# A change to a kernel

A Trainium2 kernel in Tile. Each change is traced through the code before it is run; then its result is given, and at the end why.

## The inputs

From the reference program:

~~~python
D_MODEL = 1024
BATCH = 1
SEQ = 256
DEPTH = 2
GRID_W = 64
ROPE_THETA = 10000.0
Q_BLOCK = 128
EPS = 1e-6
GQA_HEADS = 8
GQA_KV_HEADS = 2
GQA_GROUP = GQA_HEADS // GQA_KV_HEADS
GQA_HEAD_DIM = D_MODEL // 16
GQA_Q_W = GQA_HEADS * GQA_HEAD_DIM
GQA_KV_W = GQA_KV_HEADS * GQA_HEAD_DIM
MLA_HEADS = 8
MLA_NOPE_DIM = D_MODEL // 16
MLA_ROPE_DIM = D_MODEL // 32
MLA_V_DIM = D_MODEL // 16
MLA_QK_DIM = MLA_NOPE_DIM + MLA_ROPE_DIM
MLA_Q_RANK = (3 * D_MODEL) // 8
MLA_KV_RANK = D_MODEL // 4
MLA_OUT_W = MLA_HEADS * MLA_V_DIM
D_FF = 4 * D_MODEL
SPLIT_SIZES = (GQA_Q_W, GQA_KV_W, GQA_KV_W, MLA_Q_RANK, MLA_KV_RANK, MLA_ROPE_DIM, 2 * D_MODEL)
IN_W = sum(SPLIT_SIZES)
SPLIT_POINTS = [int(v) for v in np.cumsum(SPLIT_SIZES)[:-1]]
CHUNK = 64
RET_HEADS = 4
RET_DK = 64
RET_DV = 64
RET_THETA = 10000.0
DIFF_HEADS = 4
DIFF_DK = 64
DIFF_DV = 2 * DIFF_DK
ROPE_THETA_2 = 500000.0
ROPE_DIMS = DIFF_DK // 4
GLA_HEADS = 4
GLA_DK = 32
GLA_DV = 64
GLA_RANK = 16
N_GROUPS = 8
def setup_inputs(seed=0):
    out = dict(first_inputs(seed))
    for name, value in second_inputs(seed + 1).items():
        if name != "x":
            out[name + "_2"] = value
    return out
def setup_inputs(seed=0):
    import zlib
    import numpy as np
    out = dict(_drawn_inputs(seed))
    spreads = {}
    factors = {'b_mod_2': 2.992,
     'norm1_g_2': 8.0,
     'norm2_g_2': 5.113,
     'ret_norm_g_2': 8.0,
     'diff_q_g_2': 8.0,
     'diff_k_g_2': 8.0,
     'lam_q1_2': 8.0,
     'lam_k1_2': 8.0,
     'lam_q2_2': 8.0,
     'lam_k2_2': 8.0,
     'diff_sub_g_2': 8.0,
     'gla_w_a2_2': 3.653,
     'gla_b_a_2': 8.0,
     'gla_norm_g_2': 8.0,
     'router_b_2': 3.259}
    for name, (base, spread) in spreads.items():
        noise = np.random.default_rng([zlib.crc32(name.encode()), seed]).standard_normal(out[name].shape)
        drawn = base * np.exp(spread * noise) if base else spread * noise
        out[name] = jnp.asarray(drawn.astype(out[name].dtype))
    for name, factor in factors.items():
        out[name] = (out[name] * factor).astype(out[name].dtype)
    return out
~~~

## The kernel

This version passes the check below. Parts that the changes do not touch are left out, as marked.

~~~python
import math
from contextlib import ExitStack
import numpy as np
import concourse.bass as bass
import concourse.tile as tile
from concourse import mybir
from concourse._compat import with_exitstack
F = mybir.dt.float32
R = mybir.dt.float32r
BF = mybir.dt.bfloat16
I32 = mybir.dt.int32
U8 = mybir.dt.uint8
AF = mybir.ActivationFunctionType
OP = mybir.AluOpType
AX = mybir.AxisListType
PSUM = bass.MemoryType.PSUM
# ... lines 17 to 41 left out
    row = np.repeat(np.arange(rows, dtype=np.float32), 64)
# ... lines 43 to 53 left out
def constants():
# ... lines 55 to 80 left out
        same = (i[:, None] // blk) == (i[None, :] // blk)
# ... lines 82 to 88 left out
    hm = (i[:, None] // 32) == np.arange(4)[None, :]
    b2.add("hmask", hm)
# ... lines 91 to 97 left out
    m8 = _f32(np.stack(masks, 1)).reshape(128, -1)
    return np.concatenate(b.parts, 1), np.concatenate(b2.parts, 1), m8, b.cols, b2.cols
# ... lines 100 to 116 left out
def build(ctx, tc, I, out, cols, cols2, dbg=None):
# ... lines 118 to 125 left out
    def bank():
        return ps.tile([128, 512], F, name="bank", tag="bank", bufs=8)
    def mm(o, a, b, start, stop=False):
        pe.matmul(o, a, b, start=start, stop=stop, skip_group_check=True)
    def warm(n):
        p = bank()
        for _ in range(n):
# ... lines 133 to 135 left out
    def t2(shape=(128, 512), dt=F, name="t2"):
        return wk.tile(list(shape), dt, name=name, tag="t2", bufs=NT2)
# ... lines 138 to 143 left out
    tiles, when = {}, {}
# ... lines 145 to 147 left out
    both = []
    def pump():
        while st["issued"] < len(stream) and st["live"] + max(st["work"], st["reserve"]) < NSLOT:
# ... lines 151 to 154 left out
            if split == "turns":
                both.append((t, src))
                if len(both) == 2:
                    for ks, c in [(slice(a, a + TK), slice(0, n)) for a in range(0, k, TK)] if k == 8 else [
                            (slice(0, k), slice(0, 512)), *[(slice(a, a + KQ), slice(512, n)) for a in range(0, k, KQ)]]:
# ... lines 160 to 169 left out
    def done(name):
        tiles.pop(name)
# ... lines 172 to 189 left out
    def drain():
        while pieces:
            pieces.pop(0)()
    gt = {}
    def plan():
        late = []
        for name, _, k, n, split in stream:
# ... lines 197 to 201 left out
            elif split and split != "turns":
                for kk, c0, c1 in split:
                    grans.append((name, kk, c0, c1))
    def ahead(limit):
        while gst["next"] < min(limit, len(grans)):
# ... lines 207 to 213 left out
            act.activation(hi[:, :n], src, AF.Copy)
# ... lines 215 to 220 left out
    def low_part():
        if low:
            a, b, c, _ = low.pop(0)
            dve.tensor_tensor(a, b, c, op=OP.subtract)
    def gran(name, kk, c0):
# ... lines 226 to 231 left out
        if pieces:
            pieces.pop(0)()
            if not st["ffn"]:
                return gt.pop(i)
# ... lines 236 to 240 left out
        return gt.pop(i)
# ... lines 242 to 251 left out
    def chan_part(name, kk, c0, c1, bh, bl, k, banks, start, stop):
        wh, wl = gran(name, kk, c0)
        for c in range((c1 - c0) // 128):
            o = banks[c // 2][:, (c % 2) * 256:(c % 2) * 256 + 256]
            s = start and c % 2 == 0
            sl = slice(c * 128, (c + 1) * 128)
# ... lines 258 to 311 left out
    def turn_mod(back):
        for l in range(DEPTH):
# ... lines 314 to 319 left out
            act.activation(row, p[:16, :128], AF.Copy)
# ... lines 321 to 343 left out
    def rstd(ss, n, late=False):
# ... lines 345 to 354 left out
        for _ in range(3):
# ... lines 356 to 359 left out
    def diag(col, eng=None):
        d = wk.tile([128, 128], F, name="dg", tag="dg", bufs=6)
        (eng or dve).tensor_scalar(d, ident, col, None, op0=OP.mult)
        return d
    def to_pair(hi, lo, src, scale=None):
        if scale is None:
            act.activation(hi, src, AF.Copy)
            dve.tensor_tensor(lo, src, hi.bitcast(F), op=OP.subtract)
        else:
            act.activation(hi, src, AF.Copy, scale=scale)
            dve.scalar_tensor_tensor(lo, src, scale, hi.bitcast(F), op0=OP.mult, op1=OP.subtract)
    def norm_t(*a, **kw):
        for _ in norm_steps(*a, **kw):
            pass
    def norm_steps(src, dg, n, hi, lo, A, B=None):
        for k0 in range(0, n, 2):
# ... lines 376 to 395 left out
            for k, h in hs:
                act.activation(hi[:, k], h, AF.Copy)
                (pool if k % 2 else dve).tensor_tensor(lo[:, k], h, hi[:, k].bitcast(F), op=OP.subtract)
            yield
    def x_stats(steps=False):
# ... lines 401 to 408 left out
        if steps:
# ... lines 410 to 415 left out
    def x_hat(dst):
        r = x_stats()
        ahead(gst["use"] + NSPLIT)
        for h in range(2):
            for t in range(2):
                sl = slice(h * 512, (h + 1) * 512)
                if t:
                    dve.tensor_scalar(dst[:, t, sl], x[:, t, sl], r[:, t:t + 1], None, op0=OP.mult)
                else:
                    act.activation(dst[:, t, sl], x[:, t, sl], AF.Copy, scale=r[:, t:t + 1])
# ... lines 426 to 430 left out
        row = wk.tile([128, 256], F, name="trow", tag="brow", bufs=1)
        dve.tensor_copy(row, p[:, :256])
        return row
    def bcast_row(col):
        r = wk.tile([128, D], F, name="brow", tag="brow", bufs=1)
        for h in range(2):
# ... lines 437 to 440 left out
            if h:
                act.activation(r[:, 512:], p, AF.Copy)
# ... lines 443 to 445 left out
    class Post:
# ... lines 447 to 455 left out
        def add(self, sq=None):
# ... lines 457 to 463 left out
            for h in range(2):
                for t in range(2):
                    sl = slice(h * 512, (h + 1) * 512)
                    dve.scalar_tensor_tensor(x[:, t, sl], self.ag[h, t], r[:, t:t + 1], x[:, t, sl], op0=OP.mult, op1=OP.add)
    def next_norm(steps, n=2):
        for _ in range(n):
            next(steps)
        def before(k):
            if 1 <= k <= 4 - n:
                next(steps)
# ... lines 474 to 476 left out
    def mod_tail(keep=0):
        while len(mod_late) > keep:
            l, s, acc = mod_late.pop(0)
# ... lines 480 to 483 left out
    def mod_ops():
        while True:
# ... lines 486 to 490 left out
            l, s = mod_q.pop(0)
# ... lines 492 to 562 left out
    def soft_norm(P, su):
# ... lines 564 to 566 left out
        act.activation(P[:, 1], P[:, 1], AF.Copy, scale=r[:, 1:2])
        return P
    def attention(n, qk, heads_of, pair, vsrc, fill):
        Sb, PD, PT, full_, PS, cnt = {}, {}, {}, [], {}, {}
        for i in range(n + 4):
            if i < n:
                Sb[i] = qk(i)
            for h in full_:
                s = t2((128, 2, 256), name="PTs")
                src = PT.pop(h).rearrange("p (k q) -> p k q", k=2)
                if (h + h // 4) % 2:
                    act.activation(s, src, AF.Copy)
# ... lines 579 to 583 left out
            if 0 <= i - 1 < n:
                PD[i - 1] = soft(Sb.pop(i - 1))
            if 0 <= i - 2 < n:
                PD[i - 2] = soft_norm(*PD[i - 2])
            fill(i)
            for h in sorted(PS):
                if h % 2 == 0 and h + 1 in PS:
# ... lines 591 to 594 left out
                    PS.pop(h), PS.pop(h + 1)
# ... lines 596 to 599 left out
            P = PD.pop(u)
            for j, (h, t) in enumerate(heads_of(u)):
# ... lines 602 to 610 left out
    def first_layer(l):
# ... lines 612 to 618 left out
        if l == 0:
            stats.pop(0)()
        before = next_norm(norm_steps(x_chunk, None, 8, uh, ul, V(l, "pre_mix_g") if l else put_col(st["first"])), 2 if l else 1)
# ... lines 622 to 633 left out
        for i, a, b in IN_TILES:
            if i == 0:
                CT = slot("CT", [128, 2, 5, 256], R)
            o = [bank() for _ in range(2)]
# ... lines 638 to 653 left out
            for t in range(2):
                act.activation(Z[:, t, a:b], o[t][:, :b - a], AF.Copy, scale=rx[0][:, t:t + 1])
# ... lines 656 to 669 left out
        def rope_a():
# ... lines 671 to 675 left out
            for _ in range(ROPE_WAIT):
# ... lines 677 to 706 left out
        ok = [[bank() for _ in range(2)] for _ in range(2)]
# ... lines 708 to 712 left out
        for t in range(2):
            for h in range(2):
                kv = ok[t][h].rearrange("p (h e) -> p h e", e=128)
                act.activation(kb4[:, t, h * 4:h * 4 + 4, 0:64], kv[:, :, 0:64], AF.Copy, scale=r4[:, 2 + t:3 + t])
                act.activation(vb4[:, t, h * 4:h * 4 + 4, :], kv[:, :, 64:128], AF.Copy, scale=r4[:, 2 + t:3 + t])
        oq = [[bank() for _ in range(2)] for _ in range(2)]
# ... lines 719 to 723 left out
        for t in range(2):
            for h in range(2):
                act.activation(qb[:, t, h * 384:(h + 1) * 384], oq[t][h][:, :384], AF.Copy, scale=r4[:, t:t + 1])
# ... lines 727 to 750 left out
        def gate(g):
            o = [bank() for _ in range(2)]
# ... lines 753 to 769 left out
        for _ in gate(0):
            pass
        last = gate(1)
        for _ in range(6):
            next(last)
        for _ in ra_:
# ... lines 776 to 780 left out
        for t in range(2):
# ... lines 782 to 784 left out
            act.activation(qT[:, :, t * 128:(t + 1) * 128], p.rearrange("p (a q) -> p a q", a=4), AF.Copy, scale=0.125)
# ... lines 786 to 790 left out
        for _ in last:
# ... lines 792 to 797 left out
        def lat_t(h):
# ... lines 799 to 804 left out
            if h % 2:
                act.activation(A2[h][:96], src, AF.Copy)
            else:
                dve.tensor_copy(A2[h][:96], src)
        def scores(u):
# ... lines 810 to 813 left out
            else:
                a = A2.pop(u - 8)
# ... lines 816 to 822 left out
        def beside():
# ... lines 824 to 827 left out
            for g in range(2):
                o = [bank() for _ in range(2)]
# ... lines 830 to 848 left out
        def fill(i):
            if FILL_MOD[0] < i < FILL_MOD[1]:
                next(mod_gen)
            for _ in range(BESIDE[i]):
                next(bs_)
# ... lines 854 to 857 left out
        attention(16, scores, heads_of, lambda h: (Y[:, h // 8 * 2, h % 8 // 2], Y[:, h // 8 * 2 + 1, h % 8 // 2]), vsrc, fill)
# ... lines 859 to 861 left out
        for g in range(2):
# ... lines 863 to 866 left out
            def merge(o, c):
# ... lines 868 to 871 left out
                return [lambda: dve.scalar_tensor_tensor(tb, G[:, 8 + c:10 + c], 1.0, o, op0=OP.add, op1=OP.mult),
                        lambda: pool.tensor_tensor(tb, TA[:, c:c + 2], tb, op=OP.add),
                        lambda: act.activation(hi, tb, AF.Copy, scale=0.5), low]
# ... lines 875 to 877 left out
        for _ in range(2):
            pieces.pop(0)()
# ... lines 880 to 903 left out
        before = next_norm(norm_steps(x_chunk, None, 8, uh, ul, V(l, "pre_ffn_g")))
        H = slot("H", [128, 2, 2, 4, 256], R)
        def up(j):
            nm = "up%d_%d" % (l, j)
            o = [bank() for _ in range(2)]
# ... lines 909 to 913 left out
            def evac(b):
                hh = t2(name="hh")
                hi, lo = (H[:, j % 2, q, b * 2:b * 2 + 2] for q in range(2))
                return [lambda: act.activation(hh, o[b], AF.Relu), lambda: act.activation(hh, hh, AF.Square),
                        lambda: act.activation(hi, hh, AF.Copy),
# ... lines 919 to 931 left out
        acc = [[bank() for _ in range(2)] for _ in range(2)]
# ... lines 933 to 963 left out
    BD_DVE = (0, 1, 3, 5)
# ... lines 965 to 968 left out
    def tables():
# ... lines 970 to 1007 left out
        for ct, sn, a, w in ((cosR, sinR, 0, 32), (cosD, sinD, 32, 8)):
            for h in range(2):
                dve.tensor_copy(ct[:, :, h * w:(h + 1) * w], k3[:, :, a:a + w])
                dve.tensor_scalar(sn[:, :, h * w:(h + 1) * w], u3[:, :, a:a + w], 1.0 if h else -1.0, None, op0=OP.mult)
                yield
        for l in range(DEPTH):
            li = 0.8 - 0.6 * math.exp(-0.3 * l)
            pr, sm, ex = t2((128, 2, 64), name="pr"), small(2), small(2)
            for i, (a, b) in enumerate((("lam_q1_2", "lam_k1_2"), ("lam_q2_2", "lam_k2_2"))):
                dve.tensor_tensor(pr[:, i], RW(l, a), RW(l, b), op=OP.mult)
            dve.tensor_reduce(sm, pr, axis=AX.X, op=OP.add)
            act.activation(ex, sm, AF.Exp)
            dve.tensor_tensor(neglam[l], ex[:, 1:2], ex[:, 0:1], op=OP.subtract)
            dve.tensor_scalar(neglam[l], neglam[l], -li, None, op0=OP.add)
            yield
            dve.tensor_scalar(gsub[l], RW(l, "diff_sub_g_2"), 1.0 - li, None, op0=OP.mult)
            for nm in ("ret_norm_g_2", "gla_norm_g_2"):
                dve.tensor_scalar(RW(l, nm), RW(l, nm), 0.5, None, op0=OP.mult)
    def stream_second(l):
        w = kp(I["w_in_2"][l])
        add("H%d" % l, w[:, :, 3072:3344], 8, 272, full(8, 272))
        add("G%d" % l, w[:, :, 2560:3072], 8, 512, full(8, 512))
        for nm, a in (("D1", 1024), ("D2", 1536), ("D3", 2048), ("R1", 0), ("R2", 512)):
            add("%s_%d" % (nm, l), w[:, :, a:a + 512], 8, 512, full(8, 512))
        for h in range(2):
            add("out%d_%d" % (l, h), kp(I["w_out_2"][l])[:, :, h * 512:(h + 1) * 512], 8, 512, "out")
        for i in range(NE // 2):
            for nm, src, k, n in (("g", I["w_gate_2"], 8, 512), ("u", I["w_up_2"], 8, 512), ("d", I["w_down_2"], 4, 1024)):
                for e in (2 * i, 2 * i + 1):
                    rows = "o (k p) n -> p (o k) n" if nm == "d" and i == NE // 2 - 1 else "o (p k) n -> p (o k) n"
                    def of(e=e, nm=nm, src=src, rows=rows):
                        if e < FIXED:
                            return src[l, e:e + 1].rearrange(rows, p=128)
                        if nm == "g":
                            who[l, e] = nc.sync.value_load(listed[l][0][0:1, e - FIXED:e - FIXED + 1], min_val=0, max_val=NE - 1)
                        return src[l, bass.ds(who[l, e], 1)].rearrange(rows, p=128)
                    add("e%s%d_%d" % (nm, l, e), of, k, n, "turns" if nm in TURNS and i == NE // 2 - 1 else None)
    listed, who = {}, {}
    def head_norm(src, g, e, gate, dest, over=None):
        y, hold = t2((128, g, e), name="y"), {}
        def squares():
            sq, ss = t2((128, g * e), name="sq"), small(g)
            act.activation(sq, src, AF.Square)
            dve.tensor_reduce(ss, sq.rearrange("p (g e) -> p g e", e=e), axis=AX.X, op=OP.add)
            if over is None:
                hold["r"] = rstd(ss, e)
                return
            ee, r = small(g), small(g)
            pool.tensor_tensor(ee, over, over, op=OP.mult)
            pool.tensor_scalar(ee, ee, EPS, None, op0=OP.mult)
            pool.tensor_scalar(r, ss, 1.0 / e, None, op0=OP.mult)
            pool.tensor_tensor(r, r, ee, op=OP.add)
            pool.tensor_tensor(r, r, mhalf[:, :g], op=OP.pow)
            hold["r"] = r
        def norm():
            dve.tensor_tensor(y, src.rearrange("p (g e) -> p g e", e=e), hold["r"][:, :, None].to_broadcast([128, g, e]), op=OP.mult)
        def gated():
            if len(gate.shape) == 2:
                dve.tensor_tensor(dest, y.rearrange("p (t g) e -> p t (g e)", t=2), gate.rearrange("p (t c) -> p t c", t=2), op=OP.mult)
            else:
                dve.tensor_tensor(dest.rearrange("p t (g e) -> p t g e", e=e), y.rearrange("p (t g) e -> p t g e", t=2), gate, op=OP.mult)
        return [squares, norm, gated]
    def silu_gate(src, gain, dest):
        th = t2((128, 512), name="th")
        def second():
            dve.scalar_tensor_tensor(th, th, 1.0, src, op0=OP.add, op1=OP.mult)
            pool.tensor_tensor(dest.rearrange("p (g e) -> p g e", e=64), th.rearrange("p (g e) -> p g e", e=64),
                               gain[:, None, :].to_broadcast([128, 8, 64]), op=OP.mult)
        return [lambda: act.activation(th, src, AF.Tanh, scale=0.5), second]
    def second_mix(l):
        reserve(6)
        ms = lambda i: modc[l][:, i * 8:i * 8 + 8]
        c2 = slot("c2", [128, C2W + 224 + 1536 + 128])
        act.dma_start(c2[:, :C2W], I["cst2"])
        m8 = c2[:, C2W:C2W + 224].bitcast(U8)[:, :7 * 128].rearrange("p (v s) -> p v s", v=7)
        def K2(name):
            a, b = cols2[name]
            return c2[:, a:b]
        decay = K2("decay").rearrange("p (h t) -> p h t", h=4)
        GB = slot("GB", [128, 4096])
# ... lines 1088 to 1094 stand in the diff
        QK = DA[:, 0:2048].rearrange("p (s t e) -> p s t e", s=2, t=2)
        dv = DA[:, 2048:3072].rearrange("p (t e) -> p t e", t=2)
        dqT = DA[:, 3072:4096].rearrange("p (h q) -> p h q", h=4)
        a1 = small(8)
        dve.scalar_tensor_tensor(a1, ms(1), 1.0, V(l, "norm1_g_2"), op0=OP.add, op1=OP.mult)
        HT = slot("HT", [128, 2, 8, 256], R)
        hh, hl = HT[:, 0], HT[:, 1]
        before = next_norm(norm_steps(x_hat(DA[:, :2048].rearrange("p (t e) -> p t e", t=2)), None, 8, hh, hl, a1, ms(0)))
        oa, ob = bank(), bank()
        for k in range(8):
            before(k)
            wh, wl = gran("H%d" % l, k, 0)
            mm(oa[:, :256], wh[:, 0:128], hh[:, k], k == 0)
            mm(oa[:, :256], wh[:, 0:128], hl[:, k], False)
            mm(oa[:, :256], wl[:, 0:128], hh[:, k], False, k == 7)
            for t in range(2):
                q = slice(t * 128, (t + 1) * 128)
                mm3(ob[:, t * 256:(t + 1) * 256], hh[:, k, q], hl[:, k, q], wh[:, 16:272], wl[:, 16:272], k == 0 and t == 0, k == 7)
        done("H%d" % l)
        ahead(gst["use"] + 2)
        gaT = t2((16, 256), name="gaT")
        dve.tensor_copy(gaT, oa[:16, :256])
        act.activation(gr, ob, AF.Copy)
        rg_ = c2[:, C2W + 1760:].rearrange("p (s c t e) -> p s c t e", s=2, c=2, t=2)
        gcol = [small(1), small(1)]
        for s_, nm in enumerate(("diff_q_g_2", "diff_k_g_2")):
            g16 = RW(l, nm)
            pool.tensor_tensor(rg_[:, s_, 0], cosD, g16[:, None, 0:16].to_broadcast([128, 2, 16]), op=OP.mult)
            for a, b in ((0, 8), (8, 0)):
                pool.tensor_tensor(rg_[:, s_, 1, :, a:a + 8], sinD[:, :, a:a + 8], g16[:, None, b:b + 8].to_broadcast([128, 2, 8]), op=OP.mult)
            pool.tensor_scalar(gcol[s_], V(l, nm), 1.0, K2("norot"), op0=OP.subtract, op1=OP.mult)
            pool.tensor_scalar(gcol[s_], gcol[s_], 1.0, 1.0 if s_ else 0.125, op0=OP.add, op1=OP.mult)
        pool.tensor_copy(m8, GB[:, 2560:2560 + 896].rearrange("p (v s) -> p v s", v=7))
        oa, ob = bank(), bank()
        for k in range(8):
            wh, wl = gran("G%d" % l, k, 0)
            for c in range(2):
                o = oa[:, c * 256:(c + 1) * 256]
                sl = slice(c * 128, (c + 1) * 128)
                mm(o, wh[:, sl], hh[:, k], k == 0 and c == 0)
                mm(o, wh[:, sl], hl[:, k], False)
                mm(o, wl[:, sl], hh[:, k], False, k == 7)
            for t in range(2):
                q = slice(t * 128, (t + 1) * 128)
                mm3(ob[:, t * 256:(t + 1) * 256], hh[:, k, q], hl[:, k, q], wh[:, 256:512], wl[:, 256:512], k == 0 and t == 0, k == 7)
        done("G%d" % l)
        ahead(gst["use"] + 2)
        act.activation(gq, oa[:, 0:256], AF.Copy, scale=32 ** -0.5)
        dve.tensor_copy(gk, oa[:, 256:512])
        act.activation(GB[:, 512:1024], ob, AF.Copy)
        if l == 0:
            turn_mod(False)
        p = bank()
        for t in range(2):
            mm(p[:, t * 128:(t + 1) * 128], gaT[:, t * 128:(t + 1) * 128], wa2[:, l], t == 0, True)
        zt, ab = t2((128, 2, 128), name="zt"), t2((128, 256), name="ab")
        la = t2((128, 2, 128), name="la")
        dve.tensor_tensor(zt, p[:, :256].rearrange("p (t c) -> p t c", t=2), RW(l, "gla_b_a_2")[:, None, :].to_broadcast([128, 2, 128]), op=OP.add)
        ztf = zt.rearrange("p t c -> p (t c)")
        act.activation(ab, ztf, AF.Abs)
        act.activation(ab, ab, AF.Exp, scale=-1.0)
        act.activation(ab, ab, AF.Ln, bias=1.0)
        dve.tensor_scalar(ztf, ztf, 0.0, 1.0 / 16.0, op0=OP.min, op1=OP.mult)
        later(lambda: dve.scalar_tensor_tensor(la.rearrange("p t c -> p (t c)"), ab, -1.0 / 16.0, ztf, op0=OP.mult, op1=OP.add))
        MX = slot("MX", [128, 4096])
# ... lines 1160 to 1169 stand in the diff
        pool.memset(rqbd, 0.0)
        sgate = wk.tile([128, 2, 512], F, name="sgate", tag="brow", bufs=1)
        def proj(nm, evac):
            o = [bank() for _ in range(2)]
            for k in range(8):
                tok_part(nm, k, 0, 512, hh, hl, k, o, k == 0, k == 7)
                yield
            done(nm)
            later(*evac(o))
        def qk_evac(s):
            def f(o):
                ss, hold_ = small(16), {}
                v4 = QK[:, s].rearrange("p t (g e) -> p t g e", e=64)
                def squares(t):
                    sq = t2(name="sq")
                    act.activation(sq, o[t], AF.Square)
                    dve.tensor_reduce(ss[:, t * 8:(t + 1) * 8], sq.rearrange("p (g e) -> p g e", e=64), axis=AX.X, op=OP.add)
                def norm(t):
                    dve.tensor_tensor(v4[:, t], o[t].rearrange("p (g e) -> p g e", e=64),
                                      hold_["r"][:, t * 8:(t + 1) * 8][:, :, None].to_broadcast([128, 8, 64]), op=OP.mult)
                def turn():
                    rb = t2((128, 2, 8, 16), name="rb")
                    for a, b in ((0, 8), (8, 0)):
                        pool.tensor_tensor(rb[:, :, :, a:a + 8], v4[:, :, :, b:b + 8], rg_[:, s, 1][:, :, None, a:a + 8].to_broadcast([128, 2, 8, 8]), op=OP.mult)
                    pool.tensor_tensor(v4[:, :, :, 0:16], v4[:, :, :, 0:16], rg_[:, s, 0][:, :, None, :].to_broadcast([128, 2, 8, 16]), op=OP.mult)
                    pool.tensor_tensor(v4[:, :, :, 0:16], v4[:, :, :, 0:16], rb, op=OP.add)
                return [lambda: squares(0), lambda: squares(1), lambda: hold_.update(r=rstd(ss, 64, True)),
                        lambda: norm(0), lambda: norm(1), turn]
            return f
        for _ in proj("D1_%d" % l, qk_evac(0)):
            pass
        if l == 0:
            turn_mod(True)
        GA = slot("GA", [128, 4096])
        wt = GA[:, 0:2048].rearrange("p (t v q) -> p t v q", t=2, v=8)
        kw = GA[:, 2048:4096].rearrange("p (t v q) -> p t v q", t=2, v=8)
        sa = cols2["seg"][0]
        for t in range(2):
            p, q = bank(), bank()
            mm(p, la[:, t], c2[:, sa:sa + 512], True, True)
            if t == 0:
                mm(q, la[:, t], c2[:, sa + 512:sa + 1024], True, True)
            else:
                mm(q[:, :384], la[:, t], c2[:, sa + 512:sa + 896], True, True)
                mm(q[:, 384:], la[:, t], K2("prefix"), True, True)
            act.activation(wt[:, t, 0:4], p.rearrange("p (v q) -> p v q", v=4), AF.Exp)
            act.activation(wt[:, t, 4:8], q.rearrange("p (v q) -> p v q", v=4), AF.Exp)
        def keys(t):
# ... lines 1218 to 1224 stand in the diff
            rb = [t2((128, 8, 64), name="rb2") for _ in range(2)]
            def turn(t):
                v = o[t].rearrange("p (g e) -> p g e", e=64)
                for a, b in ((0, 32), (32, 0)):
                    dve.tensor_tensor(rb[t][:, :, a:a + 32], v[:, :, b:b + 32], sinR[:, t, a:a + 32][:, None, :].to_broadcast([128, 8, 32]), op=OP.mult)
            def rest(t):
                v = o[t].rearrange("p (g e) -> p g e", e=64)
                dve.tensor_tensor(rt[t], v, cosR[:, t][:, None, :].to_broadcast([128, 8, 64]), op=OP.mult)
                pool.tensor_tensor(rt[t], rt[t], rb[t], op=OP.add)
                hold["rt"] = rt
            return [lambda: turn(0), lambda: rest(0), lambda: turn(1), lambda: rest(1)]
        hold = {}
        def r2(o):
            rg = t2((128, 512), name="rg")
            def out_of(t):
                act.activation(rg[:, t * 256:(t + 1) * 256], o[t][:, 256:512], AF.Copy)
                dve.tensor_copy(rv[:, t], o[t][:, 0:256])
            return [lambda: out_of(0), lambda: out_of(1)] + silu_gate(rg, RW(l, "ret_norm_g_2"), sgate[:, 0])
        def d3(o):
            return [lambda: act.activation(dv[:, 0], o[0], AF.Copy), lambda: dve.tensor_copy(dv[:, 1], o[1])]
        later(*silu_gate(gr, RW(l, "gla_norm_g_2"), sgate[:, 1]))
        MT = []
        out_o = [None, None]
        def out_part(h, ks):
            nm = "out%d_%d" % (l, h)
            if out_o[h] is None:
                out_o[h] = [bank() for _ in range(2)]
            for k in ks:
                tok_part(nm, k, 0, 512, MT[0][:, 0], MT[0][:, 1], k, out_o[h], k == OUT_ORDER[0][0], k == OUT_ORDER[-1][-1])
        def to_mt(k0):
            p = bank()
            for k in (k0, k0 + 1):
                for t in range(2):
                    pe.transpose(p[:, (k - k0) * 256 + t * 128:(k - k0) * 256 + t * 128 + 128], mixed[:, t, k * 128:(k + 1) * 128], ident)
            to_pair(MT[0][:, 0, k0:k0 + 2], MT[0][:, 1, k0:k0 + 2], p.rearrange("p (k q) -> p k q", k=2))
        def rest():
            yield from proj("D2_%d" % l, qk_evac(1))
            yield from proj("D3_%d" % l, d3)
            yield from proj("R1_%d" % l, r1)
            yield from proj("R2_%d" % l, r2)
        rr_ = rest()
        def fill(n=1):
            for _ in range(n):
# ... lines 1268 to 1290 stand in the diff
            else:
                act.activation(Am[:, 2], p4, AF.Copy)
            fill(1)
            if v == 6:
                pool.memset(Am[64:128, t, :, 0:64], 0.0)
        fill(1)
        o = bank()
        for t in range(2):
            for h in range(4):
                oo = o[:, t * 256 + h * 64:t * 256 + h * 64 + 64]
                e = slice(h * 64, (h + 1) * 64)
                mm(oo, Am[:, t, h], gv[:, t, e], True, t == 0)
                if t:
                    mm(oo, Am[:, 2, h], gv[:, 0, e], False, True)
        drain()
        first = head_norm(o, 8, 64, sgate[:, 1], mixed[:, :, 768:1024])
        first.pop(0)()
        free(2)
        MT.append(slot("MT", [128, 2, 8, 256], R))
        reserve(0)
        for t in range(2):
            p, q = bank(), bank()
            for h in range(4):
                hs = slice(h * 128, (h + 1) * 128)
                pe.transpose(p[:, hs], QK[:, 0, t, hs], ident)
                pe.transpose(q[:, hs], QK[:, 1, t, hs], ident)
            tk = slice(t * 128, (t + 1) * 128)
            act.activation(dqT[:, :, tk], p.rearrange("p (h q) -> p h q", h=4), AF.Copy, scale=gcol[0])
            q4 = q.rearrange("p (h q) -> p h q", h=4)
            dve.tensor_scalar(kbd[0:64, :, 0, tk], q4[0:64], gcol[1][0:64], None, op0=OP.mult)
            act.activation(kbd[64:128, :, 1, tk], q4[64:128], AF.Copy, scale=gcol[1][64:128])
            fill(1)
        later(*first)
        rkT = DA[:, 1536:2048].rearrange("p (a q) -> p a q", a=2)
        Ws = [(DA[:, a * 768:a * 768 + 512].rearrange("p (j q) -> p j q", j=2),
               DA[:, a * 768 + 512:a * 768 + 768].rearrange("p (j q) -> p j q", j=2)) for a in range(2)]
        def ret_t(t):
            rt = hold["rt"]
            p = bank()
            for a in range(4):
                pe.transpose(p[:, a * 128:(a + 1) * 128], rt[t][:, 2 * a:2 * a + 2, :].rearrange("p g e -> p (g e)"), ident)
            tk = slice(t * 128, (t + 1) * 128)
            p4 = p.rearrange("p (a q) -> p a q", a=4)
            dve.tensor_copy(rqbd[0:64, :, 0, tk], p4[0:64, 0:2])
            act.activation(rqbd[64:128, :, 1, tk], p4[64:128, 0:2], AF.Copy)
            act.activation(rkT[:, :, tk], p4[:, 2:4], AF.Copy)
        def ret_scores(a):
            p, q = bank(), bank()
            mm(p, rkT[:, a, 0:128], rqbd[:, a].rearrange("p j q -> p (j q)"), True, True)
            mm(q[:, :256], rkT[:, a, 128:256], rqbd[:, a, :, 128:256], True, True)
            w0, w1 = Ws[a]
            dve.tensor_tensor(w0, p.rearrange("p (j q) -> p j q", j=2), decay[:, 2 * a:2 * a + 2, :], op=OP.mult)
            dve.tensor_tensor(w1, q[:, :256].rearrange("p (j q) -> p j q", j=2), decay[:, 2 * a:2 * a + 2, 0:128], op=OP.mult)
        dm = K2("dmask")
        units = [(h, t) for h in range(4) for t in range(2)]
        Sb, PD, AT = {}, {}, {}
        oD = []
        def d_scores(h, t):
            n = 128 * (t + 1)
            b = bank()
            v = b[:, :2 * n].rearrange("p (j k) -> p j k", j=2)
            mm(b[:, :2 * n], dqT[:, h, t * 128:(t + 1) * 128], kbd[:, h, :, 0:n], True, True)
            dve.tensor_scalar(v[:, :, n - 64:n], v[:, :, n - 64:n], dm, None, op0=OP.add)
            return v
        def d_soft(v, n, first_sum):
            nm, su = small(2), small(1)
            dve.tensor_reduce(nm, v, axis=AX.X, op=OP.max, negate=True)
            P = t2((128, 2, 256), name="P")
            for j, s_ in enumerate((first_sum, su)):
                act.activation(P[:, j, :n], v[:, j], AF.Exp, bias=nm[:, j:j + 1], accum_out=s_)
            return P, first_sum, su, n
        def d_join(P, su0, su1, n):
            r = small(1)
            dve.reciprocal(r, su1)
            dve.scalar_tensor_tensor(r, r, neglam[l], su0, op0=OP.mult, op1=OP.mult)
            dve.scalar_tensor_tensor(P[:, 0, :n], P[:, 1, :n], r, P[:, 0, :n], op0=OP.mult, op1=OP.add)
            return P
        def d_norm(pr):
            return head_norm(oD.pop(0), 4, 128, gsub[l][:, None, None, :].to_broadcast([128, 2, 2, 128]),
                             mixed[:, :, 256 + pr * 256:512 + pr * 256], sums[pr])
        nu = len(units)
        sums = [small(4) for _ in range(2)]
        turned = None
        for i in range(nu + 4):
            if i < nu:
                Sb[i] = d_scores(*units[i])
            a, h = None, turned
            if turned is not None:
                a = t2((128, 3, 128), name="aT")
                src = AT.pop(h)[:, :384].rearrange("p (b q) -> p b q", b=3)
                (act.activation(a, src, AF.Copy) if h % 2 else dve.tensor_copy(a, src))
# ... lines 1382 to 1384 left out
            if 0 <= i - 1 < nu:
                h1, t1 = units[i - 1]
                j1 = t1 * 2 + h1 % 2
                PD[i - 1] = d_soft(Sb.pop(i - 1), 128 * (t1 + 1), sums[h1 // 2][:, j1:j1 + 1])
# ... lines 1389 to 1394 left out
            fill(DIFF_FILL[i])
            if a is not None:
                if h % 2 == 0:
                    oD.append(bank())
                for tt in range(2):
                    od = oD[0][:, tt * 256 + h % 2 * 128:tt * 256 + h % 2 * 128 + 128]
                    hs = slice(h * 128, (h + 1) * 128)
# ... lines 1402 to 1409 left out
            P = PD.pop(i - 3)
# ... lines 1411 to 1417 left out
        for _ in rr_:
# ... lines 1419 to 1426 left out
        for a in range(2):
            w0, w1 = Ws[a]
            for j in range(2):
                h = 2 * a + j
                e = slice(h * 64, (h + 1) * 64)
# ... lines 1432 to 1455 left out
        for h in range(2):
            out_part(h, OUT_ORDER[3])
            done("out%d_%d" % (l, h))
            sl = slice(h * 512, (h + 1) * 512)
# ... lines 1460 to 1466 left out
    def list_turns(cnt, pl3, wg3, nblk_i, eid_i, plI, wgI):
# ... lines 1468 to 1478 left out
        for a in (0, 16):
            J = slice(a, a + 16)
# ... lines 1481 to 1501 left out
    def second_moe(l):
        ms = lambda i: modc[l][:, i * 8:i * 8 + 8]
        a2, b2, ra = route_ahead[l]
        xT = [t2((128, 2, 256), name="xT") for _ in range(4)]
        steps = x_stats(True)
        def turn(k0, on_act):
# ... lines 1508 to 1513 left out
            if on_act:
                act.activation(xT[k0 // 2], v, AF.Copy)
# ... lines 1516 to 1521 left out
        steps[0]()
        steps[1]()
# ... lines 1524 to 1533 left out
        steps[2]()
        steps[3]()
        rx = steps[4]()
# ... lines 1537 to 1550 left out
        for h in range(2):
            for t in range(2):
                act.activation(xr[t][h], x[:, t].rearrange("p (c k) -> p k c", k=8)[:, h * 4:h * 4 + 4], AF.Copy, scale=rx[:, t:t + 1])
# ... lines 1554 to 1556 left out
        b4 = bi.rearrange("p (g u w) -> p g u w", u=2, w=2)
        mx, s2 = small(32, name="mx").rearrange("p (g u) -> p g u", u=2), small(32, name="s2").rearrange("p (g u) -> p g u", u=2)
        dve.tensor_tensor(mx, b4[:, :, :, 0], b4[:, :, :, 1], op=OP.max)
        dve.tensor_tensor(s2, b4[:, :, :, 0], b4[:, :, :, 1], op=OP.add)
# ... lines 1561 to 1604 left out
        act.activation(cnt, p[:, 0:32], AF.Copy)
# ... lines 1606 to 1614 left out
        def hot(i):
            A = slice(2 * i, 2 * i + 2) if i < FIXED // 2 else slice(2 * i - FIXED, 2 * i - FIXED + 2)
# ... lines 1617 to 1623 left out
        def place(oh, og, between=None):
# ... lines 1625 to 1647 left out
            act.activation(oT, p[:, :256].rearrange("p (t q) -> p t q", t=2), AF.Copy)
            dve.tensor_copy(gp, p[:, 256:257])
            return hg, (oT, gp)
        def evac_y(py, gp, last=False):
            y = [(quarter("wl", R), quarter("wl", R)) for _ in range(2)]
# ... lines 1653 to 1661 left out
        def combine(i, oT, y):
            if not acc:
                acc.extend([bank(), bank()] for _ in range(2))
            for h in range(2):
                sl = slice(h * 512, (h + 1) * 512)
# ... lines 1667 to 1680 left out
        def block(at):
                e = pool.value_load(eid_i[0:1, bass.ds(at, 1)], min_val=0, max_val=NE - 1)
                cur = wk.tile([128, 2, 2], F, name="cur", tag="cur", bufs=1)
                for j, v in enumerate((plI, wgI)):
# ... lines 1685 to 1707 left out
                act.activation(oT, p[:, :256].rearrange("p (t q) -> p t q", t=2), AF.Copy)
# ... lines 1709 to 1717 left out
                act.activation(gs_, pg, AF.Copy)
                dve.tensor_copy(us_, pu)
                p = bank()
                for j, a in enumerate((gs_, us_)):
# ... lines 1722 to 1731 left out
                act.activation(y[0:64], py[0][0:64], AF.Copy)
# ... lines 1733 to 1738 left out
        for i in range(NE // 2):
            ea, eb = 2 * i, 2 * i + 1
            last = i == NE // 2 - 1
            def two(nm, n, lhs, outs):
                ta, tb_ = tiles["e%s%d_%d" % (nm, l, ea)], tiles["e%s%d_%d" % (nm, l, eb)]
                order = [(k, hf) for k in range(n) for hf in range(len(outs))]
                for k, hf in sorted(order, key=lambda v: v[1]) if last else order:
                    c, o = slice(hf * 512, (hf + 1) * 512), outs[hf]
# ... lines 1747 to 1756 left out
            if i == 0:
                for _ in range(3):
# ... lines 1759 to 1764 left out
            if last:
                for t in range(2):
                    for h in range(2):
                        sl = slice(h * 512, (h + 1) * 512)
# ... lines 1769 to 1771 left out
            if i == 1:
                for _ in range(5):
                    next(turns)
            if i == 2:
                for _ in turns:
# ... lines 1777 to 1780 left out
            for a in (0, 256) if last else (0,):
                sl = slice(a, a + 256 if last else 512)
                dve.tensor_tensor(u_[:, sl], sg[:, sl], pu[:, sl], op=OP.mult)
            def turn_u(n=1):
                for a in range(0, 4, 4 // n):
# ... lines 1786 to 1792 left out
                    else:
                        act.activation(uT[:, a:b], v, AF.Copy)
# ... lines 1795 to 1818 left out
    for _ in side.pop():
# ... lines 1820 to 1840 left out
def kernel(**inputs):
# ... lines 1842 to 1844 left out
    c1, c2, m8, cols, cols2 = constants()
    given = {name: np.ascontiguousarray(inputs[name]) for name in _INS}
    given.update(cst=c1, cst2=c2, m8=m8)
# ... lines 1848 to 1857 left out
~~~

## The check

Each version is built for the chip and then run in the instruction-level simulator with its race detector on. The run must end, and the outputs must be finite and agree with the reference within bounds. A version can fail by a data race, a semaphore race, a deadlock, NaN or inf, wrong values, a read of memory that it has not written, or a refusal by the build. The simulator fills memory that was never written with NaN and refuses most reads of bytes that still belong to an earlier tile. Tile gives a tile its slot at its first write; tiles of one tag take their slots in the order in which the code first writes them, while other ready work may be reordered; a deadlock over slots is found when the kernel is built. The race detector takes semaphore waits and drains, with what follows from them, as order. Queue order serves between TensorE's matmuls and transposes, except in the row-tile case below; on another engine it does not order a compute instruction's write after an earlier compute instruction's read, whatever the distance. It also counts as data races, when nothing orders them, two engines on one PSUM bank and 32-partition quadrant, reads included; two matmuls from different row tiles of one tiling mode into one bank and quadrant; and two Pool instructions in which different Q7 cores both read or both write the same 16 partitions, the cores being counted from each operand's start partition. A wait on an engine's compute instruction covers its earlier compute instructions. Most reads of SBUF or PSUM bytes last written under another tensor's name are refused, padding included.

## Change 1, to the kernel above

~~~diff
--- before.py
+++ after.py
@@ -1088,7 +1088,6 @@
         gq, gk = GB[:, 0:256], GB[:, 256:512]
         gv = GB[:, 512:1024].rearrange("p (t e) -> p t e", t=2)
         gr = GB[:, 1024:1536]
-        qbd = GB[:, 1536:2560].rearrange("p (t h q) -> p t h q", t=2, h=4)
         Am = GB[:, 2560:4096].rearrange("p (t h q) -> p t h q", t=3, h=4)
         act.dma_start(GB[:, 2560:2560 + 896], I["m8"])
         DA = slot("DA", [128, 4096])
@@ -1160,10 +1159,6 @@
         mixed = MX[:, :2048].rearrange("p (t e) -> p t e", t=2)
         kbd = MX[:, 2048:4096].rearrange("p (h j k) -> p h j k", h=4, j=2)
         pool.memset(kbd, 0.0)
-        hm = K2("hmask")
-        for t in range(2):
-            tk = slice(t * 128, (t + 1) * 128)
-            pool.tensor_tensor(qbd[:, t], gq[:, tk][:, None, :].to_broadcast([128, 4, 128]), hm[:, :, None].to_broadcast([128, 4, 128]), op=OP.mult)
         cw = C2W + 224
         rv = c2[:, cw:cw + 512].rearrange("p (t e) -> p t e", t=2)
         rqbd = c2[:, cw + 512:cw + 1536].rearrange("p (a j q) -> p a j q", a=2, j=2)
@@ -1218,7 +1213,15 @@
             nv = 8 - t
             tk = slice(t * 128, (t + 1) * 128)
             dve.tensor_tensor(kw[:, t, :nv], wt[:, t, :nv], gk[:, tk][:, None, :].to_broadcast([128, nv, 128]), op=OP.mult)
+        def queries(t, a, b):
+            tk = slice(t * 128, (t + 1) * 128)
+            (pool if t else dve).tensor_tensor(qw[t][a // 4][:, :b - a], wt[:, t, a:b], gq[:, tk][:, None, :].to_broadcast([128, b - a, 128]), op=OP.mult)
+        qw = [[t2((128, 4, 128), name="qw") for _ in range(2)] for _ in range(2)]
         keys(0)
+        queries(0, 0, 4)
+        queries(0, 4, 7)
+        queries(1, 0, 4)
+        queries(1, 4, 8)
         pieces.insert(0, lambda: keys(1))
         def r1(o):
             rt = [wk.tile([128, 512], F, name="rt", tag="macc", bufs=NACC).rearrange("p (g e) -> p g e", e=64) for _ in range(2)]
@@ -1268,23 +1271,18 @@
                 next(rr_, None)
         fill(3)
         steps = [(t, v) for t in range(2) for v in range(7)] + [(1, 7)]
-        bds = {}
-        def spread(i):
-            if i < len(steps):
-                t, v = steps[i]
-                bds[i] = t2((128, 4, 128), name="bd")
-                (dve if i in BD_DVE else pool).tensor_tensor(bds[i], qbd[:, t], wt[:, t, v][:, None, :].to_broadcast([128, 4, 128]), op=OP.mult)
-        spread(0)
-        spread(1)
+        def by_head(keys_, q):
+            p = bank()
+            for h in range(4):
+                r = slice(h * 32, h * 32 + 32)
+                mm(p[:, h * 128:(h + 1) * 128], keys_[r], q[r], True, True)
+            return p
         for i, (t, v) in enumerate(steps):
             tk = slice(t * 128, (t + 1) * 128)
             if v == 0:
-                p = bank()
-                mm(p, gk[:, tk], qbd[:, t].rearrange("p h q -> p (h q)"), True, True)
+                p = by_head(gk[:, tk], gq[:, tk])
                 act.activation(Am[:, t], p.rearrange("p (h q) -> p h q", h=4), AF.Copy)
-            p = bank()
-            mm(p, kw[:, t if v < 7 else 0, v], bds.pop(i).rearrange("p h q -> p (h q)"), True, True)
-            spread(i + 2)
+            p = by_head(kw[:, t if v < 7 else 0, v], qw[t][v // 4][:, v % 4])
             p4 = p.rearrange("p (h q) -> p h q", h=4)
             if v < 7:
                 dve.copy_predicated(Am[:, t], m8[:, v][:, None, :].to_broadcast([128, 4, 128]), p4)
~~~

### Trace

1. The diff, hunk by hunk.
- Hunk 1 removes the view `qbd` of `GB[:, 1536:2560]`.
- Hunk 2 removes `hm` and the two Pool products that wrote `qbd` from `gq` and `hmask`.
- Hunk 3 adds `queries` and four tiles `qw` of tag `t2`, each [128, 4, 128] fp32. VectorE writes `qw[0]`, Pool writes `qw[1]`, both from `wt` and `gq`.
- Hunk 4 removes `bds`, `spread` and the two full-K matmuls. It adds `by_head`: one `bank()` tile and four matmuls with K=32, operands on partitions `h*32:h*32+32`, output in columns `h*128:(h+1)*128`.

2. Hunks 1 and 2. Does anything still read `qbd`, `hm` or the unwritten columns 1536:2560 of `GB`? The printed readers of `qbd` were `spread` and the `v == 0` matmul, both removed. The other views are `gq` 0:256, `gk` 256:512, `gv` 512:1024, `gr` 1024:1536 and `Am` 2560:4096, none touching the gap. The removed Pool block carried a wait on the ScalarE write of `gq`. The new readers of `gq` get their own waits from Tile, since `gq` is written by `act.activation(gq, oa[:, 0:256], AF.Copy, scale=32 ** -0.5)` into the tracked tile `GB` earlier in program order.

3. Hunk 3, written ranges. The loop before it writes `wt[:, t, 0:4]` and `wt[:, t, 4:8]` for t = 0 and 1, so every read of `wt` is covered.
- `queries(0, 0, 4)` writes `qw[0][0][:, :4]` from `wt[:, 0, 0:4]`.
- `queries(0, 4, 7)` writes `qw[0][1][:, :3]` from `wt[:, 0, 4:7]`; index 3 stays unwritten.
- `queries(1, 0, 4)` writes all of `qw[1][0]`.
- `queries(1, 4, 8)` writes all of `qw[1][1]`.

The readers are `qw[t][v // 4][:, v % 4]` over `steps`. Trip (0,0) reads `qw[0][0][:, 0]`. Trip (0,6) reads `qw[0][1][:, 2]`, the highest index used there. Trip (1,3) reads `qw[1][0][:, 3]`. The last trip (1,7) reads `qw[1][1][:, 3]`, written by `queries(1, 4, 8)`. The step (0,7) does not exist, so the unwritten index is never read.

On the key side, trip (1,7) reads `kw[:, 0, 7]`; `keys(0)` has `nv = 8` and writes it. For t = 1, `nv = 7` covers v = 0..6. The diff does not move `keys(1)`, which stays the first queued piece.

4. Hunk 3, legality and neighbours. All operands of `queries` are fp32 in SBUF and start at partition 0, so Pool touches no PSUM and the two VectorE inputs start in the same quadrant. On VectorE the neighbour `keys(0)` only reads `wt` as well and writes `kw`, a different range. On Pool, `queries(1, 0, 4)` and `queries(1, 4, 8)` both read `gq[:, 128:256]` from partition 0 over 128 partitions. Core k therefore serves partitions 16k..16k+15 in both instructions, and no two different cores meet on one group.

5. Hunk 3, slots. Four `t2` tiles of 2048 bytes per partition are now live from `queries` until trips 3, 6, 10 and 14 of the steps loop. Before, at most two `bds` tiles were live at a time in code order, taken from just before the loop on. Meanwhile `silu_gate` takes `th`, `qk_evac(1)` takes `sq` twice and `rb`, and `la`, `ab`, `zt` may still be live. The tag's slot size does not grow, as the default `t2` shape is already (128, 512) fp32. The value of `NT2` is left out, so a slot cycle can be neither shown nor excluded from the printed lines.

6. Hunk 4, values. The old product contracted over 128 channels with `qbd` zeroed outside head h by `hmask`, which is `i // 32 == h`. That equals a contraction over partitions 32h..32h+31 alone. The new matmul contracts `keys_[r]` ([32, 128]) with `q[r]` ([32, 128]) into [128 keys, 128 queries]. The factor `gq * wt[:, t, v]` is the same as `qbd * wt` on the surviving rows. The column layout `(h q)` is kept.

The flags are `True, True` on each of the four matmuls. Does a later start destroy an earlier head's result? The Trainium skill, page "PSUM — Partial Sum Buffer", states that a first matmul clears only the written-bits over the bank, not the data. Each head's columns are written once and never accumulated, so the data of head 0 survives the starts of heads 1 to 3. Arithmetic in order, the result is unchanged.

7. Hunk 4, operand positions. For h = 0, 1, 2, 3 both operands start at partitions 0, 32, 64 and 96, with K = 32. The Trainium skill, page "TensorE: Matmul & The Clock Gate", states that the tile position follows the operands' start partitions and may be 0, 32, 64 or 96. All four are legal there. The outputs start at PSUM partition 0 with M = 128, so the positions are (0,0), (32,0), (64,0) and (96,0): four different row tiles of one tiling mode, 32 rows by 128 columns.

8. Hunk 4, the bank. `p = bank()` stands outside the loop `for h in range(4)`, and `bank()` returns [128, 512] fp32, which is 2048 bytes per partition, exactly one bank. The writes are:
- h = 0: bytes 0..511, partitions 0..127, row tile 0.
- h = 1: bytes 512..1023, partitions 0..127, row tile 32.
- h = 2: bytes 1024..1535, row tile 64.
- h = 3: bytes 1536..2047, row tile 96.

All four write all four quadrants of one bank. What orders h = 0 before h = 1? Both are on TensorE, one after the other in `by_head`. Their columns are disjoint and neither reads what the other writes. Tile serializes same-bank pairs of two engines, but gives two TensorE instructions queue order only. The check does not take queue order across row tiles. The input waits of h = 1 are on ScalarE's `gq` and VectorE's `gk`, which do not follow from the completion of h = 0. The Trainium skill, page "PSUM — Partial Sum Buffer", states that different row tiles cannot access one bank at the same time, that software must synchronize them, and that such writes into one bank and quadrant were measured to collide. `mm` passes only `start`, `stop` and `skip_group_check`, and `by_head` contains no wait or drain. The pair h = 0, h = 1 is thus an unordered bank conflict.

9. First occurrence and the rest. The first call is `by_head(gk[:, tk], gq[:, tk])` at i = 0, t = 0, v = 0 in `second_mix(0)`. The pattern repeats in all 17 calls per layer: 15 steps plus two `v == 0` calls. The number of `bank()` calls per trip is unchanged, so PSUM slot pressure stays as it was. The readers `act.activation(Am[:, t], ...)` and `dve.copy_predicated` are on other engines and wait for the matmuls on the same tile.

10. Weighing. The conflict of step 8 does not depend on the schedule: four matmuls of different row tiles write one bank and the same quadrants with only queue order between them. A slot deadlock from step 5 would be found earlier, at build, but it is only possible and rests on the unseen `NT2`. Values and written ranges close in steps 3 and 6. The forecast is that the kernel builds and the race detector reports a data race between the h = 0 and h = 1 matmuls of the first `by_head` call.

Verdict before the run: it fails with a data race (chance of passing: 4 in 100).

### Result

The version failed with a data race.

~~~text
PsumBankConflict: PSUM bank conflict (core 0): PE WRITE(bank_9022) and the earlier PE WRITE(bank_9022) both use PSUM bank 6, partitions 0-31, and nothing orders them: the earlier instruction is PE instruction #4860 and engine PE is only synchronized with PE instructions through #4838. PSUM collision: two Tensor Engine matmuls from different row tiles (stationary operands at SBUF partitions 0 and 32, tiling mode 32x128) write the same PSUM bank quadrant (partitions 0-127 and 0-127) without ordering. The PE array runs different row tiles of one tiling mode concurrently; on trn2 this is NRT error 1004 (PSUM_COLLISION) at 4 or more fp32 columns per matmul and silently wrong sums at 1-2 columns.
Prior Instruction I-9023 :  PE Matmult out=[dt.float32@bank_9022_set:[[512, 128], [1, 128]]] in=[dt.float32@GB_8512_set:[[4096, 32], [1, 128]], dt.float32@GB_8512_set+256:[[4096, 32], [1, 128]]] start_tensor_calc=True stop_tensor_calc=True tile_size=(32, 128) tile_position=(0, 0) 
Current Instruction I-9024 :  PE Matmult out=[dt.float32@bank_9022_set+128:[[512, 128], [1, 128]]] in=[dt.float32@GB_8512_set+131072:[[4096, 32], [1, 128]], dt.float32@GB_8512_set+131328:[[4096, 32], [1, 128]]] start_tensor_calc=True stop_tensor_calc=True tile_size=(32, 128) tile_position=(32, 0) 
~~~

## Trying a fix

Step 8 found this fault: `PE WRITE(bank_9022)` at `tile_position=(32, 0)` is h = 1, and I-9023 at `(0, 0)` is h = 0, both in bank 6. A repair needs one bank per row tile; evacuating each before the next `bank()` avoids holding four.

~~~diff
--- before.py
+++ after.py
@@ -1273,20 +1273,19 @@
         steps = [(t, v) for t in range(2) for v in range(7)] + [(1, 7)]
         def by_head(keys_, q):
-            p = bank()
             for h in range(4):
+                p = bank()
                 r = slice(h * 32, h * 32 + 32)
-                mm(p[:, h * 128:(h + 1) * 128], keys_[r], q[r], True, True)
-            return p
+                mm(p[:, :128], keys_[r], q[r], True, True)
+                yield h, p[:, :128]
         for i, (t, v) in enumerate(steps):
             tk = slice(t * 128, (t + 1) * 128)
             if v == 0:
-                p = by_head(gk[:, tk], gq[:, tk])
-                act.activation(Am[:, t], p.rearrange("p (h q) -> p h q", h=4), AF.Copy)
-            p = by_head(kw[:, t if v < 7 else 0, v], qw[t][v // 4][:, v % 4])
-            p4 = p.rearrange("p (h q) -> p h q", h=4)
-            if v < 7:
-                dve.copy_predicated(Am[:, t], m8[:, v][:, None, :].to_broadcast([128, 4, 128]), p4)
-            else:
-                act.activation(Am[:, 2], p4, AF.Copy)
+                for h, ph in by_head(gk[:, tk], gq[:, tk]):
+                    act.activation(Am[:, t, h], ph, AF.Copy)
+            for h, ph in by_head(kw[:, t if v < 7 else 0, v], qw[t][v // 4][:, v % 4]):
+                if v < 7:
+                    dve.copy_predicated(Am[:, t, h], m8[:, v], ph)
+                else:
+                    act.activation(Am[:, 2, h], ph, AF.Copy)
             fill(1)
             if v == 6:
~~~

Each head writes its own `bank` tile, and a reused slot waits for the ScalarE or VectorE reader, which itself waited for the old matmul. In code order only one such tile is live at a time, as before, so eight slots should suffice. Masks, columns and values per head stay the same. The risks are the two-dimensional `copy_predicated` form, and a fault in `qw` or elsewhere that the first race hid, since the simulation stopped there. Passing is likely. Chance of passing: 87 in 100.

The patched version passed the check.

The pass confirms, in the simulator (not on a chip), that the kernel ends, agrees with the reference and keeps the row tiles apart. This cures the fault: each head's product has its own bank tile, with order added only where a slot is reused. Given up is the single reader per product: 17 readers per layer become 68. The full-K removal stays. The try's statement that a repair needs one bank per row tile is too strict: a wait on the earlier matmul's completion before the next row tile writes the bank would also order the writes. No other printed place splits a matmul by row tile.

## Why change 1 failed

Different row tiles of one tiling mode run concurrently, so queue order does not keep their writes to one bank and quadrant apart; the message and the page on PSUM that step 8 cites both say so. Before the change, one matmul over all 128 partitions filled the bank from a single row tile. A chip would be harmed: at 128 columns per matmul, both sources give `PSUM_COLLISION`, status 1004 (not run on a chip).

The trace in hindsight. Step 8 decided it, and the message bears out the call that step 9 names. Step 5 rested on the left-out `NT2`; the kernel was built and simulated, which settles that four `qw` tiles cause no slot deadlock. The same run shows that the build accepted the partition starts of step 7. The failing run reached no comparison of values; the patched version, which keeps the same products and the same `qw` and `kw` ranges, agreed with the reference, as steps 3 and 6 had argued. Step 8's remark on the input waits rested on Tile's described behaviour; the message does not list those waits, but it confirms that none of them orders the pair.

To carry over. When a matmul is split along K into matmuls whose operands start in different row tiles, list the bank and quadrants each one writes. Disjoint columns of one bank do not separate row tiles of one tiling mode; where two of them would write the same bank and quadrant, give each its own PSUM tile or put a wait for the earlier one's completion or an explicit drain between them.
